# A change to a kernel

A Trainium2 kernel in Tile. Each change is traced through the code before it is run; then its result is given, and at the end why.

## The inputs

From the reference program:

~~~python
D_MODEL = 1024
BATCH = 1
SEQ = 256
DEPTH = 1
HEAD_DIM = 64
MIX_WIDTH = D_MODEL
FOX_WIDTH = MIX_WIDTH // 2
SB_WIDTH = MIX_WIDTH - FOX_WIDTH
N_FOX_HEADS = FOX_WIDTH // HEAD_DIM
N_SB_HEADS = SB_WIDTH // HEAD_DIM
IN_PROJ_WIDTH = 3 * FOX_WIDTH + 3 * SB_WIDTH + N_FOX_HEADS
Q_BLOCK = 128
N_MEM = 256
N_XATTN_HEADS = 4
XATTN_HEAD_DIM = D_MODEL // N_XATTN_HEADS
N_GROUPS = 4
EXPERTS_PER_GROUP = 4
N_EXPERTS = N_GROUPS * EXPERTS_PER_GROUP
TOP_K_IN_GROUP = 2
D_FF_EXPERT = D_MODEL // 4
EPS = 1e-6
DEPTH_2 = 2
GRID_W = 64
CTX_LEN = 256
GROUP_W = D_MODEL // N_GROUPS
A_HEADS = GROUP_W // HEAD_DIM
A_KV_HEADS = A_HEADS // 2
A_WINDOW = 128
BLK = 128
CONV_CH = GROUP_W
CONV_K = 31
C_HEADS = GROUP_W // HEAD_DIM
C_QK_DIM = HEAD_DIM // 2
C_V_DIM = HEAD_DIM
D_HEADS = GROUP_W // HEAD_DIM
NA_KH = 8
NA_KW = 16
FFN_HIDDEN = -(-8 * D_MODEL // (3 * 256)) * 256
IN_WIDTH = sum(PROJ_SIZES)
SPLIT_IDX = tuple(int(v) for v in np.cumsum(PROJ_SIZES)[:-1])
def setup_inputs(seed=0):
    out = dict(first_inputs(seed))
    for name, value in second_inputs(seed + 1).items():
        if name != "x":
            out[name + "_2"] = value
    return out
def setup_inputs(seed=0):
    import zlib
    import numpy as np
    out = dict(_drawn_inputs(seed))
    spreads = {}
    factors = {'norm_fox_out': 2.826,
     'norm_sb_out': 2.811,
     'norm_xattn': 8.0,
     'norm_mem': 8.0,
     'norm_ffn': 3.066,
     'b_router_group': 195.369,
     'b_router_expert': 6.523,
     'attn_sink_2': 34.484,
     'conv_b_2': 8.0,
     'conv_ln_g_2': 10.114,
     'conv_ln_b_2': 50.886,
     'diff_lq1_2': 8.0,
     'diff_lk1_2': 8.0,
     'diff_lq2_2': 7.302,
     'diff_lk2_2': 8.0,
     'diff_subln_g_2': 11.863,
     'na_rpb_2': 44.591,
     'norm_final': 7.928,
     'norm2_g_2': 3.949}
    for name, (base, spread) in spreads.items():
        noise = np.random.default_rng([zlib.crc32(name.encode()), seed]).standard_normal(out[name].shape)
        drawn = base * np.exp(spread * noise) if base else spread * noise
        out[name] = __import__('jax').numpy.asarray(drawn.astype(out[name].dtype))
    for name, factor in factors.items():
        out[name] = (out[name] * factor).astype(out[name].dtype)
    return out
~~~

## The kernel

This version passes the check below. Parts that the changes do not touch are left out, as marked.

~~~python
import math
import numpy as np
import concourse.bass as bass
import concourse.tile as tile
from concourse import mybir
F32 = mybir.dt.float32
F32R = mybir.dt.float32r
BF = mybir.dt.bfloat16
I32 = mybir.dt.int32
AF = mybir.ActivationFunctionType
ALU = mybir.AluOpType
AX = mybir.AxisListType
PS = bass.MemoryType.PSUM
P = 128
D = 1024
T = 256
KC = 8
NEG = -1e30
EPS = 1e-6
FF = 2816
# ... lines 21 to 26 stand in the diff
    i = np.arange(P)
    c = {}
    c["ident"] = (i[:, None] == i[None, :]).astype(np.float32)
# ... lines 30 to 52 left out
    dmask = np.tile(dm, (2, 4))
    def rope(dim):
# ... lines 55 to 64 left out
    cc, sc = rope(32)
    four = np.broadcast_to(np.array([4, 3, 2, 1], np.float32), (P, 4))
    slots = np.broadcast_to(np.arange(1, 65, dtype=np.float32), (P, 64))
    fold = (i[:, None] % 64 == np.arange(64)[None, :]).astype(np.float32)
    masks = np.concatenate([c["cmask"], c["lmask"], c["smask"], dmask], axis=1)
    adasel = (i[:, None] % 32 == np.arange(2)[None, :]).astype(np.float32)
    return np.concatenate([base, four, slots, fold, adasel, ca, sa, cc, sc, masks], axis=1)
NBASE = P * len(_CONST) + 134
NCONST = NBASE + 4 * T
# ... lines 74 to 84 left out
def _layout(inp):
# ... lines 86 to 92 left out
    def put(name, a):
        nonlocal off
        a = np.ascontiguousarray(a).reshape(P, -1)
        _SMALL[name] = (off, a.shape[1])
        off += a.shape[1]
        cols.append(a)
# ... lines 99 to 110 left out
    for l in range(2):
# ... lines 112 to 120 left out
        put(f"subln_{l}", np.tile(g["diff_subln_g_2"][l], 2))
# ... lines 122 to 130 left out
    gu = np.concatenate([g["w_exp_gate"][0], g["w_exp_up"][0]], axis=2).reshape(16, 2, 4, P, 512)
# ... lines 132 to 139 left out
    for l in range(2):
        out[f"w_ada_{l}"] = _pack(g["w_ada_2"][l], 256)
        out[f"w_in2_{l}"] = _pack(g["w_in_2"][l][:, pin], 256)
        out[f"w_out2_{l}"] = _pack(g["w_out_2"][l][pout], 256)
        out[f"w_g_{l}"] = _pack(g["w_gate_2"][l], 256)
        out[f"w_u_{l}"] = _pack(g["w_up_2"][l], 256)
# ... lines 146 to 152 stand in the diff
    def __init__(self, nc, tc, ins, out, small):
        self.nc, self.tc, self.ins, self.out, self.small_at = nc, tc, ins, out, small
        self.n_ev = 0
    cur = ""
    def mark(self, label):
        if label[:1] != "+":
            self.cur = label
        if self.marks is not None:
            self.marks.append((self.nc.next_id(), label))
    def sm(self, name, i=None, n=1):
        o, w = self.small_at[name]
        if i is None:
            return self.small[:, o:o + w]
        return self.small[:, o + i:o + i + n]
    def cst(self, name):
        i = _CONST.index(name)
        return self.const[:, i * P:(i + 1) * P]
    @staticmethod
    def kt(t, n=T):
        return t.rearrange("p (k n) -> p k n", n=n)
    def mm(self, ps, a, b, start, stop):
        self.nc.tensor.matmul(ps, a, b, start=start, stop=stop, skip_group_check=True)
    def bank(self, pool, name):
        return pool.tile([P, 512], F32, name=name)
    def act_pair(self, pool, n=KC, tag="x", w=T):
        return tuple(pool.tile([P, n, w], F32R, name=tag + s) for s in "hl")
    def evict(self, out, ps):
        self.n_ev += 1
        if self.n_ev % 2:
            self.nc.scalar.copy(out, ps)
        else:
            self.nc.vector.tensor_copy(out, ps)
    def split(self, hi, lo, src):
        self.nc.scalar.copy(hi, src)
        self.nc.vector.tensor_sub(lo, src, hi.bitcast(F32))
    def wtile(self, src, kc, cw):
        nc = self.nc
        w = []
        n = kc // 2 * cw
        for i in range(2):
            r = self.wraw.tile([P, 1024], F32, name="wraw")[:, :n]
            nc.sync.dma_start(r, src[:, i * n:i * n + n])
            hi = self.whi.tile([P, 1024], F32R, name="whi")
            lo = self.wlo.tile([P, 1024], F32R, name="wlo")
            nc.scalar.copy(hi[:, :n], r)
            nc.vector.tensor_sub(lo[:, :n], r, hi[:, :n].bitcast(F32))
            hv, lv = self.kt(hi[:, :n], cw), self.kt(lo[:, :n], cw)
            w += [(hv[:, k], lv[:, k]) for k in range(kc // 2)]
        return w
# ... lines 202 to 212 left out
        ps = self.bank(*(pool or (self.ps_mm, "mm")))
# ... lines 214 to 216 left out
        ps = self.bank(self.ps_mm, "mm")
# ... lines 218 to 222 left out
    def rstd(self, ps, inv):
        nc = self.nc
        a = self.st.tile([P, T], F32, name="rs_a")
        y = self.st.tile([P, T], F32, name="rs_y")
        u = self.st.tile([P, T], F32, name="rs_u")
        nc.scalar.activation(u, ps, AF.Ln, scale=inv, bias=self.eps)
        nc.scalar.activation(y, u, AF.Exp, scale=-0.5)
        nc.vector.tensor_scalar(a, ps, -0.5 * inv, -0.5 * EPS, op0=ALU.mult, op1=ALU.add)
        nc.vector.tensor_mul(u, a, y)
        nc.vector.tensor_mul(u, u, y)
        nc.vector.scalar_tensor_tensor(y, u, 1.5, y, op0=ALU.add, op1=ALU.mult)
        return y
    def sumsq(self, x, kc, lhs):
        nc = self.nc
        ps = self.bank(self.ps_t, "pt")[:, :T]
        for h in range(0, kc, 2):
            n = min(2, kc - h)
            sq = self.kt(self.sq.tile([P, 2 * T], F32, name="sq")[:, :n * T])
            nc.scalar.activation(sq, x[:, h:h + n], AF.Square)
            parts = [sq[:, i] for i in range(n)]
            if h + 2 < kc:
                red = self.sq.tile([P, T], F32, name="red")
                nc.vector.tensor_add(red, parts[0], parts[1])
                parts = [red]
            for i, p in enumerate(parts):
                self.mm(ps, lhs, p, h == 0 and i == 0, h + 2 >= kc and i == n - 1)
        return ps
    def norm(self, x, kc, gain, act, keep=None):
# ... lines 251 to 260 left out
    def norm_mod(self, x, gs, sh, act):
        nc = self.nc
        r = self.rstd(self.sumsq(x, KC, self.ones), 1.0 / D)
        for k in range(KC):
            y = self.yt.tile([P, T], F32, name="ym")
            hi, lo = act[0][:, k], act[1][:, k]
            nc.vector.scalar_tensor_tensor(y, x[:, k], gs(k), r, op0=ALU.mult, op1=ALU.mult)
            nc.scalar.activation(hi, y, AF.Identity, bias=sh(k))
            nc.vector.scalar_tensor_tensor(lo, y, sh(k), hi.bitcast(F32), op0=ALU.add, op1=ALU.subtract)
    def norm_out(self, x, gain):
        nc = self.nc
        r = self.rstd(self.sumsq(x, KC, self.ones), 1.0 / D)
        for k in range(KC):
            nc.vector.scalar_tensor_tensor(x[:, k], x[:, k], gain(k), r, op0=ALU.mult, op1=ALU.mult)
    def soft(self, ss, nk, sink=None, scale=1.0):
        nc = self.nc
        n = len(ss)
        nm = self.tiny.tile([P, 16], F32, name="nm")
        mx, sm, r, t = (nm[:, 4 * i:4 * i + n] for i in range(4))
        ps = []
# ... lines 281 to 298 left out
        ps = self.bank(self.ps_t, "pt")
        for j, b in enumerate(blocks):
            self.nc.tensor.transpose(ps[:, j * P:(j + 1) * P], b, self.cst("ident"))
# ... lines 302 to 315 left out
    def pv(self, po, qt, v, pT):
# ... lines 317 to 319 left out
    def run(self, stop=None):
        nc, tc = self.nc, self.tc
        from contextlib import ExitStack
        with ExitStack() as st:
# ... lines 324 to 332 left out
            self.ctx = k.tile([P, KC, T], F32, name="ctx")
            self.small = k.tile([P, self.ins["small"].shape[1]], F32, name="small")
            self.const = k.tile([P, NBASE], F32, name="const")
# ... lines 336 to 345 left out
            nc.vector.tensor_copy(self.constb[:, 0:P], self.cst("ident"))
            self.identb, self.cmask, self.lmask, self.smask = (self.constb[:, i * P:(i + 1) * P] for i in range(4))
            self.dmask = self.constb[:, 4 * P:]
            o = len(_CONST) * P
            self.four = self.const[:, o:o + 4]
            self.slots = self.const[:, o + 4:o + 68]
            self.fold = self.const[:, o + 68:o + 132]
            self.adasel = self.const[:, o + 132:o + 134]
# ... lines 354 to 387 stand in the diff
        for name, n in (("mm", 2), ("s", 3), ("t", 2), ("o", 1)):
            setattr(self, "ps_" + name, st.enter_context(self.tc.tile_pool(name=f"ps_{name}_{tag}", bufs=n, space=PS, **PSW)))
    def finish(self):
# ... lines 391 to 407 stand in the diff
        with tc.tile_pool(name="m1", bufs=1) as m:
            xn = self.act_pair(m)
            wf = self.kt(self.sm("w_f"), 8)
            pf = self.bank(self.ps_s, "s")
            def gates(h, y):
                for tt in range(2):
                    for k in range(2):
# ... lines 415 to 421 stand in the diff
            nc.scalar.activation(f[:, 1], f[:, 0], AF.Abs)
            nc.scalar.activation(f[:, 2], f[:, 1], AF.Exp, scale=-1.0)
            nc.scalar.activation(f[:, 1], f[:, 2], AF.Ln, bias=1.0)
            nc.vector.scalar_tensor_tensor(f[:, 3], f[:, 0], 0.0, f[:, 1], op0=ALU.min, op1=ALU.subtract)
            pc = self.bank(self.ps_t, "pt")
            self.mm(pc[0:8, 0:P], f[:, 3, 0:8], self.cst("tri"), True, True)
            self.mm(pc[0:8, P:2 * P], f[:, 3, 0:8], self.ones, False, False)
            self.mm(pc[0:8, P:2 * P], f[:, 3, 8:16], self.cst("tri"), False, True)
            ncT = m.tile([8, T], F32, name="ncT")
            nc.scalar.mul(ncT, pc[0:8, 0:T], -1.0)
            masks = self.wraw.tile([P, 1024], F32, name="wraw")
            nc.sync.dma_start(masks[:, 0:NMASK], self.ins["const"][:, NCONST:])
            nc.vector.tensor_copy(self.constb[:, P:], masks[:, 0:NMASK])
            oc = m.tile([P, KC, T], F32, name="oc")
            for side in range(2):
                self.mark("m1")
# ... lines 438 to 464 stand in the diff
        self.mark("fox")
        for c in range(2):
            po = self.bank(self.ps_o, "po")
            h = 4 * half + 2 * c
            for qt in range(2):
                nk = P * (qt + 1)
                ss = [self.bank(self.ps_s, "s")[:, :nk] for i in range(2)]
                for i, s in enumerate(ss):
                    bs = slice(64 * i, 64 * i + 64)
                    mm(s, q[bs, c, qt * P:qt * P + P], k[bs, c, :nk], True, False)
                for i, s in enumerate(ss):
                    mm(s, self.cst("ident")[0:8, h + i:h + i + 1].to_broadcast([8, P]), ncT[:, :nk], False, False)
                    mm(s[:, nk - P:nk], self.identb, self.cmask, False, True)
# ... lines 478 to 483 stand in the diff
        ntri = self.cst("ntri")
        self.mark("sb")
        for c in range(2):
            po = self.bank(self.ps_o, "po")
            pT = self.pt.tile([P, 2, 4, P], F32, name="pT").rearrange("p h n q -> p h (n q)")
            zs = [self.bank(self.ps_s, "s") for i in range(2)]
            for ks, qs, zc in ((0, 0, slice(0, T)), (P, P, slice(T, T + P))):
                for i, z in enumerate(zs):
                    bs = slice(64 * i, 64 * i + 64)
                    mm(z[:, zc], k[bs, c, ks:ks + P], q[bs, c, qs:T], ks == 0, False)
            for i, z in enumerate(zs):
# ... lines 495 to 500 left out
                nc.scalar.activation(a, a, AF.Ln, bias=1.0)
# ... lines 502 to 504 left out
                mm(z[:, T:384], ntri, sp[:, T:384], False, True)
                nc.scalar.activation(pT[:, i, 0:384], z[:, 0:384], AF.Exp)
            for j, w0, w1, o in ((0, 0, T, slice(0, T)), (1, T, 384, slice(P, T))):
# ... lines 508 to 518 stand in the diff
        self.mv = self.b1.tile([P, 2, D], F32, name="mv")
        for t in range(4):
            self.evict(self.mk[:, 2 * t:2 * t + 2], self.kt(self.fpair(self.wtile(self.ins["w_xkv"][t], KC, 256), mn)))
            yield
        for t in range(4):
            ps = self.tpair(self.wtile(self.ins["w_xkv"][4 + t], KC, 256), mn)
            self.evict(self.mv[:, :, t * T:(t + 1) * T], self.kt(ps))
            yield
    def xattn(self):
        nc, tc = self.nc, self.tc
        mm = self.mm
        self.mark("xa")
# ... lines 531 to 537 stand in the diff
            ox = self.act_pair(m)
            k, v = self.mk, self.mv
            self.mark("xatt")
            for h in range(4):
                pT = self.pt.tile([P, 2, 4, P], F32, name="pT").rearrange("p h n q -> p (h n q)")
                ss = [self.bank(self.ps_s, "s") for qt in range(2)]
                for qt, s in enumerate(ss):
                    for j in range(2):
                        mm(s[:, :T], q[:, 2 * h + j, qt * P:qt * P + P], k[:, 2 * h + j], j == 0, j == 1)
                ps, r = self.soft(ss, T, scale=0.0625)
                for qt, p in enumerate(ps):
                    nc.vector.tensor_scalar(p[:, :T], p[:, :T], r[:, qt:qt + 1], None, op0=ALU.mult)
                self.transp(pT[:, 0:512], [p[:, kc * P:kc * P + P] for kc in range(2) for p in ps])
                pT = self.kt(pT[:, 0:512])
                po = self.bank(self.ps_o, "po")
                for j in range(2):
# ... lines 554 to 563 stand in the diff
        nc = self.nc
        mm = self.mm
        self.mark("route")
        b1 = self.b1
        wr = self.kt(self.sm("w_router"), 20)
        ps = self.bank(self.ps_s, "s")
        self.xt = tuple(b1.tile([P, 2, D], F32R, name=nm) for nm in ("mk", "mv"))
        def use(h, y):
            for tt in range(2):
                for k in range(2):
                    mm(ps[:, tt * 20:tt * 20 + 20], y[:, k, tt * P:tt * P + P], wr[:, h + k],
                       tt == 0 and h + k == 0, h + k == KC - 1)
            pt = self.bank(self.ps_t, "pt")
            for tt in range(2):
                for k in range(2):
# ... lines 579 to 584 stand in the diff
        lg = r[:, :, 0:20]
        V.tensor_add(lg, self.kt(ps[:, 0:40], 20), self.sm("b_router").rearrange("p (o n) -> p o n", o=1).to_broadcast([P, 2, 20]))
        bc = lambda v, n=4: v.to_broadcast([P, 2, n])
# ... lines 588 to 590 left out
        def first_max(val, mx, oh, t1, t2):
            V.tensor_reduce(mx, val, axis=AX.X, op=ALU.max)
            V.tensor_tensor(t1, val, bc(mx), op=ALU.is_equal)
# ... lines 594 to 602 left out
        V.tensor_reduce(t2, t1, axis=AX.X, op=ALU.add)
# ... lines 604 to 614 left out
        V.tensor_scalar(t2, ex, 1.0, None, op0=ALU.add)
# ... lines 616 to 622 left out
        gate, sel = a(64, 16), a(80, 16)
        V.tensor_mul(cells(sel), grid(og, True), grid(o1, False))
        V.tensor_mul(cells(gate), grid(og, True), grid(t1, False))
        self.gate = b1.tile([P, 2, 16, 2], F32R, name="gate")
        V.tensor_copy(self.gate[:, :, :, 0], gate)
        V.tensor_sub(self.gate[:, :, :, 1], gate, self.gate[:, :, :, 0].bitcast(F32))
        ps = self.bank(self.ps_t, "pt")
# ... lines 630 to 641 left out
    def moe(self):
        nc, tc = self.nc, self.tc
        self.mark("moe")
        with tc.tile_pool(name="moe", bufs=1) as self.mp, tc.tile_pool(name="ps_y", bufs=1, space=PS, **PSW) as self.ps_y, \
                tc.tile_pool(name="ps_r", bufs=4, space=PS, **PSW) as self.ps_r:
            self.moe_round(0)
            most = nc.values_load(self.most[0:1, 0:1], min_val=0, max_val=T)
            with tc.If(most > 64):
                self.moe_round(1)
                with tc.If(most > 128):
                    self.moe_round(2)
                    with tc.If(most > 192):
                        self.moe_round(3)
        self.exp_tables()
    def moe_round(self, r):
        nc, mp = self.nc, self.mp
# ... lines 658 to 665 stand in the diff
            pos = mp.tile([P, 2, 16], F32, name="pos")
            V.tensor_scalar(pos, self.pos, -64.0 * r, None, op0=ALU.add)
        for tt in range(2):
            V.tensor_tensor(G[:, tt], pos[:, tt].rearrange("p (e o) -> p e o", o=1).to_broadcast([P, 16, 64]),
# ... lines 670 to 699 stand in the diff
            nc.gpsimd.tensor_copy(gd.rearrange("p t (h s) -> p t h s", h=2),
# ... lines 701 to 753 stand in the diff
            V.tensor_add(xs, xs, self.kt(yps[j]))
    def ada_prep(self):
        nc = self.nc
        c = self.sm("c")
        e = self.work.tile([P, 16], F32, name="cs_e")
        self.cs = self.keep.tile([P, KC, 32], F32, name="cs")
# ... lines 760 to 763 left out
    def ada_tiles(self):
        nc = self.nc
# ... lines 766 to 772 stand in the diff
                    raw = self.kt(self.wraw.tile([P, 1024], F32, name="wraw"))
                    nc.sync.dma_start(raw, self.kt(self.ins[f"w_ada_{l}"][t])[:, 4 * h:4 * h + 4])
                    for g in range(4):
                        mm(ps[32 * g:32 * g + 32, 0:T], self.cs[:, 4 * h + g], raw[:, g], h == 0, h == 1)
                self.evict(row, ps[:, 0:T])
                pf = self.bank(self.ps_t, "pt")
# ... lines 779 to 781 left out
                b = self.sm(f"b_ada_{l}", c0, 2)
                a = self.ada[l][t // 4][:, c0 % 8:c0 % 8 + 2]
                up = lambda v: v.rearrange("p (c o) -> p c o", o=1).to_broadcast([P, 2, 2])
                nc.vector.tensor_add(a, pf[:, 0:4].rearrange("p (c s) -> p c s", s=2), up(b))
# ... lines 786 to 791 stand in the diff
        kv = {}
        kv["ka"] = pool.tile([P, 1, T], F32, name=tag + "ka")
        kv["va"] = pool.tile([P, 2, P], F32, name=tag + "va")
        for g in "cd":
            kv["k" + g] = pool.tile([P, 2, T], F32, name=tag + "k" + g)
            kv["v" + g] = pool.tile([P, 2, T], F32, name=tag + "v" + g)
        return kv
    def ctx_chain(self):
# ... lines 800 to 815 stand in the diff
                o = res[:, 2 * t + c]
# ... lines 817 to 851 stand in the diff
        res = [(self.x, 0), (self.ctx, 1)][:2 - l]
        n = T * len(res)
        with tc.tile_pool(name=f"ffn{l}", bufs=1) as m:
            act = self.act_pair(m, w=n)
# ... lines 856 to 868 stand in the diff
                        else:
                            ps += [self.bank(pool, b) for c in range(2)]
                            self.fgemm(ps, w, act)
                    for i in range(len(pg)):
                        s = self.work.tile([P, 512], F32, name="silu")
                        nc.scalar.activation(s, pg[i], AF.Silu)
                        nc.vector.tensor_mul(s, s, pu[i])
                        k = 2 // len(pg)
                        sl = slice(cp + i * k, cp + i * k + k)
                        self.split(hh[:, sl], hl[:, sl], self.kt(s, n))
                for oc in range(8):
                    w = self.wtile(self.ins[f"w_d_{l}{hf}"][oc], nc_, P)
                    ps = self.bank(self.ps_mm, "mm")
                    self.fgemm([ps[:, :n]], w, (hh, hl))
# ... lines 883 to 904 stand in the diff
        act = streams[0][0]
        roped = streams[0][2]
        nk = T * len(kvs)
        def qproj(t, scale, which):
            q = m.tile([P, 2, T], F32, name=tag + "q", bufs=2)
            ps = self.fpair(W(t), act)
            if roped and which is not None:
                self.rope(q, ps, scale, which)
# ... lines 913 to 927 left out
        def scores(q, g, c, rows, qt, more=None):
            ss = [self.bank(self.ps_s, "s") for _ in rows]
            kc = 0 if g == "a" else c
            more = more or (lambda i: ())
# ... lines 932 to 945 left out
        acc = m.tile([P, 2, T], F32, name=tag + "acc")
        nc.vector.memset(ub[:, :, 0:15], 0.0)
        nc.vector.memset(ub[:, :, T + 15:T + 30], 0.0)
        e = self.work.tile([P, 512], F32, name="silu")
# ... lines 950 to 961 left out
        lam = m.tile([P, 8], F32, name=tag + "lam")
# ... lines 963 to 975 left out
        yield
        for c in range(2):
            po = self.bank(self.ps_o, "po")
            for qt in range(2):
                ps, r = self.soft(scores(q, "c", c, [slice(b, b + 32) for b in range(0, P, 32)], qt), nk)
                for i in range(0, 4, 2):
                    p0, p1 = ps[i][:, :nk], ps[i + 1][:, :nk]
# ... lines 983 to 993 stand in the diff
        w = W(1)
        for a, kv, rp, _ in streams:
            ps = self.fpair(w, a)
            vaf = self.work.tile([P, 512], F32, name="silu")[:, :T]
            self.evict(vaf, ps[:, T:2 * T])
            if rp:
                self.rope(kv["ka"], ps, 1.0, 0)
# ... lines 1001 to 1003 left out
        yield
        q = qproj(0, 0.125, 0)
        yield
        for c in range(2):
            po = self.bank(self.ps_o, "po")
            for qt in range(2):
                o = P * (1 - qt)
# ... lines 1011 to 1018 stand in the diff
        q = qproj(7, 0.125, None)
        yield
        vproj(9, "d")
        yield
        self.mark(tag + "LN")
        ps = self.bank(self.ps_t, "pt")
        for c in range(2):
            mm(ps[:, :T], self.ones, acc[:, c], c == 0, c == 1)
        mu = self.sq.tile([P, T], F32, name="red")
        nc.scalar.mul(mu, ps[:, :T], 1.0 / 256)
        for c in range(2):
            nc.vector.tensor_sub(acc[:, c], acc[:, c], mu)
        r = self.rstd(self.sumsq(acc, 2, self.ones), 1.0 / 256)
        for c in range(2):
            nc.vector.tensor_mul(acc[:, c], acc[:, c], r)
            nc.vector.tensor_scalar(acc[:, c], acc[:, c], self.sm(f"conv_ln_g_{l}", c), self.sm(f"conv_ln_b_{l}", c),
# ... lines 1035 to 1055 stand in the diff
        nc.scalar.activation(out, out, AF.Exp)
        nc.scalar.activation(out, out, AF.Ln, bias=1.0)
        nc.scalar.activation(out, out, AF.Exp, scale=-1.0)
def kernel(**inputs):
    import concourse.bacc as _bacc
    from concourse.bass_utils import run_bass_kernel_spmd as _run
    arrays = _layout(inputs)
    nc = _bacc.Bacc("TRN2", target_bir_lowering=False, num_devices=1, dynamic_dma_scratch_size=1024)
    ins = {k: nc.dram_tensor(f"in_{k}", v.shape, mybir.dt.from_np(v.dtype), kind="ExternalInput").ap() for k, v in arrays.items()}
# ... lines 1065 to 1071 left out
~~~

## The check

Each version is built for the chip and then run in the instruction-level simulator with its race detector on. The run must end, and the outputs must be finite and agree with the reference within bounds. A version can fail by a data race, a semaphore race, a deadlock, NaN or inf, wrong values, a read of memory that it has not written, or a refusal by the build. The simulator fills memory that was never written with NaN and refuses most reads of bytes that still belong to an earlier tile. Tile gives a tile its slot at its first write; tiles of one tag take their slots in the order in which the code first writes them, while other ready work may be reordered; a deadlock over slots is found when the kernel is built.

## Change 1, to the kernel above

~~~diff
--- before.py
+++ after.py
@@ -21,6 +21,9 @@
 NF = FF // P
 LATE = 1500
 PSW = dict(reuse_waits="tile")
+PLAN = {"n0": "aaaa", "q00": "a", "k00": "a", "v00": "ammmmm", "q01": "a", "k01": "a", "v01": "ammmmm", "q10": "a", "k10": "a", "v10": "acc",
+        "q11": "a", "k11": "a", "v11": "acc", "o": "aa", "x": "cc", "h3": "cccc", "r": "ccccc", "n1": "aa", "y0": "aaaa",
+        "y0.13": "aaaaaaaaaa", "F0": "aaaa", "F0.4": "aa", "F0.8": "aa", "y1": "aaaaaa"}
 FSPLIT = (((0, 8), (8, 8), (16, 6)), ((0, 12), (12, 10)))
 _CONST = ["ident", "ntri", "tri", "perm_a", "perm_c", "blk64"]
 def _constants():
@@ -146,7 +149,7 @@
         for i, (c0, n) in enumerate(FSPLIT[l]):
             out[f"w_d_{l}{i}"] = _pack(g["w_down_2"][l][c0 * P:(c0 + n) * P], P)
         b = g["na_rpb_2"][l][:, dr, dc]
-        out[f"rpb_{l}"] = np.ascontiguousarray(b.reshape(4, 2, P, T).transpose(2, 0, 1, 3)).reshape(P, 8 * T)
+        out[f"rpb_{l}"] = np.ascontiguousarray(b.reshape(2, 2, 2, P, T).transpose(3, 0, 2, 1, 4)).reshape(P, 8 * T)
     return out
 class Net:
     marks = None
@@ -354,34 +357,36 @@
             self.ada = [[k.tile([P, KC, 2], F32, name=f"ada{l}{i}") for i in range(6)] for l in range(2)]
             self.exp_tables()
             self.ada_prep()
-            self.gens = {"ada": self.ada_tiles()}
-            with tc.tile_pool(name="b1", bufs=1) as self.b1:
-                with ExitStack() as ps:
-                    self.cc = ps.enter_context(tc.tile_pool(name="cc", bufs=1))
-                    self.psum(ps, "a")
-                    self.gens["mem"] = self.mem_kv()
-                    self.gens["ctx"] = self.ctx_chain()
-                    self.mixer1()
-                    if stop == "mix":
+            self.gens = {"a": self.ada_tiles()}
+            with tc.tile_pool(name="cc", bufs=1) as self.cc:
+                with tc.tile_pool(name="b1", bufs=1) as self.b1:
+                    with ExitStack() as ps:
+                        self.psum(ps, "a")
+                        self.gens["m"] = self.mem_kv()
+                        self.gens["c"] = self.ctx_chain()
+                        self.mixer1()
+                        if stop == "mix":
+                            return self.finish()
+                        self.xattn()
+                        if stop == "xattn":
+                            return self.finish()
+                        self.route()
+                    self.moe()
+                    if stop == "moe":
                         return self.finish()
-                    self.xattn()
-                    if stop == "xattn":
-                        return self.finish()
-                    self.route()
-                    self.run_all("ctx")
-                self.moe()
-                if stop == "moe":
-                    return self.finish()
-            self.psum(st, "b")
-            self.rp = pool("rope", 1)
-            self.rope_t = self.rp.tile([P, 4, T], F32, name="rope_t")
-            nc.sync.dma_start(self.rope_t, self.kt(self.ins["const"][:, NBASE:NCONST]))
-            self.norm_out(self.x, lambda c: self.sm("norm_final", c))
-            self.fill("ada", 5)
-            for l in range(2):
-                self.layer(l, stop)
-                if stop and stop.startswith(f"l{l}"):
-                    return self.finish()
+                self.psum(st, "b")
+                self.norm_out(self.x, lambda c: self.sm("norm_final", c))
+                self.at("n1")
+                self.mix(0)
+            if stop == "l0mix":
+                return self.finish()
+            self.ffn(0)
+            if stop == "l0x":
+                return self.finish()
+            self.mix(1)
+            if stop == "l1mix":
+                return self.finish()
+            self.ffn(1)
             self.norm_out(self.x, lambda c: self.sm("final_g", c))
             self.finish()
     def psum(self, st, tag):
@@ -391,17 +396,14 @@
         self.nc.sync.dma_start(self.kt(self.out), self.x)
     def exp_tables(self):
         self.nc.scalar.preload_act_table_set("natural_log_exp_and_others")
-    def fill(self, name, n):
-        g = self.gens[name]
-        self.mark("+" + name)
-        for _ in range(n):
-            try:
-                next(g)
-            except StopIteration:
-                break
+    def at(self, site):
+        for g in PLAN.get(site, ""):
+            self.fill(g, 1)
+    def fill(self, g, n=10 ** 6):
+        self.mark({"a": "+ada", "m": "+mem", "c": "+ctx"}[g])
+        for _, _ in zip(range(n), self.gens[g]):
+            pass
         self.mark(self.cur)
-    def run_all(self, name):
-        self.fill(name, 10 ** 6)
     def mixer1(self):
         nc, tc = self.nc, self.tc
         self.mark("m1")
@@ -415,7 +417,7 @@
                         self.mm(pf[:, tt * 8:tt * 8 + 8], y[:, k, tt * P:tt * P + P], wf[:, h + k],
                                 tt == 0 and h + k == 0, h + k == KC - 1)
             self.norm(self.x, KC, lambda c: self.sm("norm_mix", c), xn, gates)
-            self.fill("ada", 4)
+            self.at("n0")
             f = m.tile([P, 4, 16], F32, name="f")
             for tt in range(2):
                 nc.vector.tensor_add(f[:, 0, tt * 8:tt * 8 + 8], pf[:, tt * 8:tt * 8 + 8], self.sm("b_forget"))
@@ -438,27 +440,28 @@
                 W = lambda i: self.wtile(self.ins["w_in"][side * 6 + i], KC, 256)
                 for half in range(2):
                     q, kk, v = (m.tile([P, 2, T], F32, name=nm, bufs=2) for nm in "qkv")
+                    sh = f"{side}{half}"
                     nc.scalar.mul(q, self.kt(self.fpair(W(half), xn)), 0.125)
-                    self.fill("ada", 1)
+                    self.at("q" + sh)
                     self.evict(kk, self.kt(self.fpair(W(2 + half), xn)))
-                    self.fill("ada", 1)
+                    self.at("k" + sh)
                     self.evict(v, self.kt(self.tpair(W(4 + half), xn)))
-                    self.fill("ada", 1)
-                    self.fill(*(("ctx", 3) if side else ("mem", 5)))
+                    self.at("v" + sh)
                     (self.fox if side == 0 else self.stick)(q, kk, v, oc[:, side * 4:side * 4 + 4], ncT, half)
-            self.fill("ctx", 2)
+            self.fill("m")
             self.mark("m1out")
             mx = self.act_pair(m)
             for side in range(2):
                 s = slice(side * 4, side * 4 + 4)
                 self.norm(oc[:, s], 4, lambda c: self.sm("norm_out", side * 4 + c), (mx[0][:, s], mx[1][:, s]))
-            self.fill("ada", 2)
+            self.at("o")
             self.proj_add("w_out", mx)
     def proj_add(self, name, act):
         for t in range(4):
             ps = self.fpair(self.wtile(self.ins[name][t], KC, 256), act)
             xs = self.x[:, 2 * t:2 * t + 2]
             self.nc.vector.tensor_add(xs, xs, self.kt(ps))
+            self.at(f"{name}{t}")
     def fox(self, q, k, v, oc, ncT, half):
         nc = self.nc
         mm = self.mm
@@ -478,6 +481,7 @@
                 pT = self.weigh(*self.soft(ss, nk), qt + 1)
                 self.pv(po, qt, [[v[:, j, c * P + b:c * P + b + 64] for b in (0, 64)] for j in range(qt + 1)], pT)
             self.evict(oc[:, 2 * half + c], po[:, 0:T])
+            self.at(f"f{half}{c}")
     def stick(self, q, k, v, oc, ncT, half):
         nc = self.nc
         mm = self.mm
@@ -508,11 +512,12 @@
                 for i in range(2):
                     mm(po[64 * i:64 * i + 64, o], v[:, j, c * P + 64 * i:c * P + 64 * i + 64], pT[:, i, w0:w1], j == 0, j == 1)
             self.evict(oc[:, 2 * half + c], po[:, 0:T])
+            self.at(f"s{half}{c}")
     def mem_kv(self):
         nc = self.nc
         mem = self.b1.tile([P, KC, T], F32, name="mk")
         nc.sync.dma_start(mem, self.kt(self.ins["mem"]))
-        mn = self.act_pair(self.b1, tag="f")
+        mn = self.act_pair(self.cc, tag="f")
         self.norm(mem, KC, lambda c: self.sm("norm_mem", c), mn)
         yield
         self.mk = self.b1.tile([P, KC, T], F32, name="mk")
@@ -531,7 +536,7 @@
         with tc.tile_pool(name="xa", bufs=1) as m:
             xn = self.act_pair(m)
             self.norm(self.x, KC, lambda c: self.sm("norm_xattn", c), xn)
-            self.fill("ctx", 2)
+            self.at("x")
             q = m.tile([P, KC, T], F32, name="q")
             for t in range(4):
                 self.evict(q[:, 2 * t:2 * t + 2], self.kt(self.fpair(self.wtile(self.ins["w_xq"][t], KC, 256), xn)))
@@ -554,10 +559,8 @@
                     for kc in range(2):
                         mm(po[:, j * T:(j + 1) * T], v[:, kc, h * T + j * P:h * T + j * P + P], pT[:, kc], j == 0 and kc == 0, kc == 1)
                 s = slice(2 * h, 2 * h + 2)
-                o = self.kt(self.work.tile([P, 512], F32, name="silu"))
-                self.evict(o, self.kt(po))
-                self.split(ox[0][:, s], ox[1][:, s], o)
-            self.fill("ctx", 4)
+                self.split(ox[0][:, s], ox[1][:, s], self.kt(po))
+                self.at(f"h{h}")
             self.mark("xo")
             self.proj_add("w_xo", ox)
     def route(self):
@@ -579,6 +582,7 @@
                     nc.tensor.transpose(pt[:, tt * T + k * P:tt * T + k * P + P], y[:, k, tt * P:tt * P + P], self.cst("ident"))
             self.split(self.xt[0][:, :, h * P:h * P + T], self.xt[1][:, :, h * P:h * P + T], self.kt(pt))
         self.norm(self.x, KC, lambda c: self.sm("norm_ffn", c), None, use)
+        self.at("r")
         V = nc.vector
         r = b1.tile([P, 2, 128], F32, name="route")
         a = lambda o, n=4: r[:, :, o:o + n]
@@ -658,8 +662,6 @@
         mm = self.mm
         V = nc.vector
         rot = lambda: self.bank(self.ps_r, "r")
-        ident = mp.tile([P, P], F32R, name="identr")
-        V.tensor_copy(ident, self.cst("ident"))
         G = mp.tile([P, 2, 16, 64], F32R, name="G")
         pos = self.pos
         if r:
@@ -670,30 +672,33 @@
                             self.slots.rearrange("p (o s) -> p o s", o=1).to_broadcast([P, 16, 64]), op=ALU.is_equal)
         yps = [self.bank(self.ps_y, f"y{j}") for j in range(4)]
         gs = mp.tile([P, 16], F32, name="gs")
+        def raws(src):
+            out = []
+            for i in range(2):
+                raw = self.wraw.tile([P, 1024], F32, name="wraw")
+                nc.sync.dma_start(raw, src[:, i * 1024:i * 1024 + 1024])
+                out.append(raw)
+            return out
         def gather(g):
-            pool, nms = (self.b1, ("fh", "fl")) if g % 2 == 0 else (mp, ("xg0", "xg1"))
-            out = []
-            for half in range(2):
-                xg = pool.tile([P, 4, 512], F32R, name=nms[half])
-                for k in range(4):
-                    ps = rot()
-                    c = (4 * half + k) * P
+            xg = mp.tile([P, KC, T], F32, name="xg", bufs=2)
+            for k in range(0, KC, 2):
+                ps = rot()
+                for i in range(2):
+                    c = (k + i) * P
                     for hl in range(2):
                         for tt in range(2):
-                            mm(ps[:, hl * T:hl * T + T], self.xt[hl][:, tt, c:c + P], G[:, tt, 4 * g:4 * g + 4],
-                               hl == 0 and tt == 0, tt == 1)
-                    self.evict(xg[:, k].rearrange("p (e h s) -> p h e s", e=4, h=2), ps.rearrange("p (h e s) -> p h e s", h=2, e=4))
-                out += [xg[:, k].rearrange("p (e c) -> p e c", e=4) for k in range(4)]
-            return out
+                            mm(ps[:, i * T:i * T + T], self.xt[hl][:, tt, c:c + P], G[:, tt, 4 * g:4 * g + 4],
+                               i == 0 and hl == 0 and tt == 0, hl == 1 and tt == 1)
+                self.evict(xg[:, k:k + 2], self.kt(ps))
+            return xg
         def up(e, xg):
-            e4 = e % 4
             pg = rot()
-            w = self.wtile(self.ins["w_egu"][e, 0], 4, 512) + self.wtile(self.ins["w_egu"][e, 1], 4, 512)
-            for k, (wh, wl) in enumerate(w):
-                mm(pg, xg[k][:, e4], wh, k == 0, False)
-                mm(pg, xg[k][:, e4], wl, False, k == KC - 1)
+            w = raws(self.ins["w_egu"][e, 0]) + raws(self.ins["w_egu"][e, 1])
+            for k in range(KC):
+                h = 64 * (k % 2)
+                mm(pg[h:h + 64], xg[:, k, (e % 4) * 64:(e % 4) * 64 + 64], self.kt(w[k // 2], 512)[:, k % 2], k < 2, k >= KC - 2)
             gu = self.work.tile([P, 512], F32, name="silu")
-            nc.scalar.copy(gu, pg)
+            self.evict(gu, pg)
             return gu
         def mid(e, gu):
             gd = mp.tile([P, 2, P], F32R, name="gd", bufs=2)
@@ -701,53 +706,53 @@
                                   G[:, :, e].bitcast(F32).rearrange("p t (o s) -> p t o s", o=1).to_broadcast([P, 2, 2, 64]))
             pS = rot()
             for tt in range(2):
-                mm(pS[:, tt * P:tt * P + P], gd[:, tt], ident, tt == 0, True)
-                mm(pS[:, T:T + 2], gd[:, tt], self.gate[:, tt, e], False, tt == 1)
+                nc.tensor.transpose(pS[:, tt * P:tt * P + P], gd[:, tt].bitcast(F32), self.cst("ident"))
+            for tt in range(2):
+                mm(pS[:, T:T + 2], gd[:, tt], self.gate[:, tt, e], tt == 0, tt == 1)
             S = mp.tile([P, T], F32R, name="S", bufs=2)
             self.evict(S, pS[:, 0:T])
             V.tensor_reduce(gs[:, e:e + 1], pS[:, T:T + 2], axis=AX.X, op=ALU.add)
             pt = rot()
             for c in range(4):
-                mm(pt[:, c * 64:c * 64 + 64], gu[:, c * P:c * P + P], self.fold, c == 0, True)
-            s = mp.tile([P, P], F32, name="sl", bufs=2)
-            hid = mp.tile([P, 2, 2, 64], F32R, name="hid", bufs=2)
-            nc.scalar.activation(s, pt[:, 0:P], AF.Silu)
-            V.tensor_mul(s, s, pt[:, P:2 * P])
-            self.split(hid[:, :, 0], hid[:, :, 1], self.kt(s, 64))
+                nc.tensor.transpose(pt[:, c * P:c * P + P], gu[:, c * P:c * P + P], self.cst("ident"))
+            pv = pt.rearrange("p (c h s) -> p c h s", h=2, s=64)
+            half = mp.tile([P, 4, 64], F32, name="half")
+            s = mp.tile([P, 4, 64], F32, name="sl")
+            nc.scalar.copy(half, pv[:, :, 0])
+            V.tensor_add(s, half, pv[:, :, 1])
+            hid = mp.tile([P, 2, 64], F32, name="hid", bufs=2)
+            nc.scalar.activation(hid, s[:, 0:2], AF.Silu)
+            V.tensor_mul(hid, hid, s[:, 2:4])
             return S, hid
         def down(e, hid):
-            w = self.wtile(self.ins["w_ed"][e], 2, D)
-            out = []
-            for half in range(2):
-                hs = slice(half * 512, half * 512 + 512)
-                pd = rot()
-                for c, (wh, wl) in enumerate(w):
-                    hc = hid[:, c].rearrange("p h s -> p (h s)")
-                    mm(pd, hc, wh[:, hs], c == 0, False)
-                    mm(pd, hc, wl[:, hs], False, c == 1)
-                oh = mp.tile([P, 512], F32R, name="oh", bufs=2)
-                ol = mp.tile([P, 512], F32R, name="ol", bufs=2)
-                nc.scalar.mul(oh, pd, gs[:, e:e + 1])
-                V.scalar_tensor_tensor(ol, pd, gs[:, e:e + 1], oh.bitcast(F32), op0=ALU.mult, op1=ALU.subtract)
-                out.append((oh, ol))
-            return out
+            w = raws(self.ins["w_ed"][e])
+            pd = rot()
+            for c in range(2):
+                for h in range(2):
+                    mm(pd[64 * h:64 * h + 64], hid[:, c], w[c][:, h * 512:h * 512 + 512], c == 0, c == 1)
+            oh = mp.tile([P, 512], F32R, name="oh", bufs=2)
+            ol = mp.tile([P, 512], F32R, name="ol", bufs=2)
+            nc.scalar.mul(oh, pd, gs[:, e:e + 1])
+            V.scalar_tensor_tensor(ol, pd, gs[:, e:e + 1], oh.bitcast(F32), op0=ALU.mult, op1=ALU.subtract)
+            return oh, ol
         def scatter(e, S, out):
-            for half, (oh, ol) in enumerate(out):
-                for k in range(4):
-                    y = yps[2 * half + k // 2][:, (k % 2) * T:(k % 2) * T + T]
-                    mm(y, oh[:, k * P:k * P + P], S, e == 0 and k % 2 == 0, False)
-                    mm(y, ol[:, k * P:k * P + P], S, False, e == 15)
+            for k in range(4):
+                for i, o in enumerate(out):
+                    for h in range(2):
+                        hs = slice(64 * h, 64 * h + 64)
+                        mm(yps[2 * h + k // 2][:, (k % 2) * T:(k % 2) * T + T], o[hs, k * P:k * P + P], S[hs],
+                           e == 0 and k % 2 == 0 and i == 0, e == 15 and i == 1)
         xg, gus, mids = {0: gather(0)}, {}, {}
-        for e in range(18):
+        for e in range(17):
             if e < 16:
                 gus[e] = up(e, xg[e // 4])
-            if 1 <= e <= 16:
+            if e:
                 out = down(e - 1, mids[e - 1][1])
             if e < 16:
                 if e % 4 == 1 and e < 12:
                     xg[e // 4 + 1] = gather(e // 4 + 1)
                 mids[e] = mid(e, gus[e])
-            if 1 <= e <= 16:
+            if e:
                 scatter(e - 1, mids[e - 1][0], out)
         for j in range(4):
             xs = self.x[:, 2 * j:2 * j + 2]
@@ -766,7 +771,6 @@
         mm = self.mm
         for l in range(2):
             for t in range(24):
-                yield
                 ps = self.bank(self.ps_mm, "mm")
                 row = self.work.tile([P, T], F32, name="adarow", bufs=1)
                 for h in range(2):
@@ -786,6 +790,7 @@
                 if t // 4 in (1, 4):
                     g = self.sm(f"norm{1 if t // 4 == 1 else 2}_{l}", c0 % 8, 2)
                     nc.vector.scalar_tensor_tensor(a, a, 1.0, up(g), op0=ALU.add, op1=ALU.mult)
+                yield
     def ad(self, l, which, s):
         return lambda c: self.ada[l][which][:, c, s:s + 1]
     def kv_tiles(self, pool, tag):
@@ -800,16 +805,16 @@
         self.kvc = self.kv_tiles(self.keep, "c")
         nc = self.nc
         nc.sync.dma_start(self.ctx, self.kt(self.ins["ctx"]))
-        act = self.act_pair(self.b1, tag="f")
+        act = self.act_pair(self.cc, tag="f")
         self.norm_mod(self.ctx, self.ad(0, 1, 1), self.ad(0, 0, 1), act)
         yield
         ycat = self.cc.tile([P, KC, T], F32, name="ycat")
-        yield from self.mixer2(0, self.cc, [(act, self.kvc, False, True)], [self.kvc], ycat, "+")
-        mx = self.act_pair(self.b1, tag="f")
-        yield from self.out2(0, ycat, mx, self.ctx, 1)
-    def out2(self, l, ycat, mx, res, s):
+        yield from self.mixer2(0, self.cc, [(act, self.kvc, False, True)], [self.kvc], lambda k, n, v: self.evict(ycat[:, k:k + n], v), "+")
+        mx = self.act_pair(self.cc, tag="f")
         for k in range(0, KC, 2):
             self.split(mx[0][:, k:k + 2], mx[1][:, k:k + 2], ycat[:, k:k + 2])
+        yield from self.out2(0, mx, self.ctx, 1)
+    def out2(self, l, mx, res, s):
         for t in range(4):
             ps = self.fpair(self.wtile(self.ins[f"w_out2_{l}"][t], KC, 256), mx)
             for c in range(2):
@@ -817,35 +822,31 @@
                 self.nc.vector.scalar_tensor_tensor(o, ps[:, c * T:(c + 1) * T], self.ad(l, 2, s)(2 * t + c), o,
                                                     op0=ALU.mult, op1=ALU.add)
             yield
-    def layer(self, l, stop):
+    def mix(self, l):
         nc, tc = self.nc, self.tc
         self.mark("n1")
         with tc.tile_pool(name=f"l{l}", bufs=1) as lp:
+            self.rope_t = lp.tile([P, 4, T], F32, name="rope_t")
+            nc.sync.dma_start(self.rope_t, self.kt(self.ins["const"][:, NBASE:NCONST]))
+            act = self.act_pair(lp)
+            self.norm_mod(self.x, self.ad(l, 1, 0), self.ad(l, 0, 0), act)
+            kvx = self.kv_tiles(lp, "x")
+            streams = [(act, kvx, True, True)]
+            if l:
+                act_c = self.act_pair(lp, tag="c")
+                self.norm_mod(self.ctx, self.ad(l, 1, 1), self.ad(l, 0, 1), act_c)
+                self.kvc = self.kv_tiles(self.keep, "c")
+                streams += [(act_c, self.kvc, False, False)]
+            self.at(f"y{l}")
+            mx = self.act_pair(lp, tag="m")
+            put = lambda k, n, v: self.split(mx[0][:, k:k + n], mx[1][:, k:k + n], v)
+            for i, _ in enumerate(self.mixer2(l, lp, streams, [kvx, self.kvc], put, "")):
+                self.at(f"y{l}.{i}")
+            self.mark("wout2")
+            for i, _ in enumerate(self.out2(l, mx, self.x, 0)):
+                self.at(f"w{l}.{i}")
             if l == 0:
-                act = self.act_pair(lp)
-                self.norm_mod(self.x, self.ad(l, 1, 0), self.ad(l, 0, 0), act)
-                kvx = self.kv_tiles(lp, "x")
-                streams = [(act, kvx, True, True)]
-            else:
-                act = self.act_pair(lp)
-                act_c = self.act_pair(lp, tag="c")
-                self.norm_mod(self.x, self.ad(l, 1, 0), self.ad(l, 0, 0), act)
-                self.norm_mod(self.ctx, self.ad(l, 1, 1), self.ad(l, 0, 1), act_c)
-                kvx = self.kv_tiles(lp, "x")
-                self.kvc = self.kv_tiles(self.keep, "c")
-                streams = [(act, kvx, True, True), (act_c, self.kvc, False, False)]
-            self.fill("ada", 4)
-            ycat = lp.tile([P, KC, T], F32, name="ycat")
-            for _ in self.mixer2(l, lp, streams, [kvx, self.kvc], ycat, ""):
-                pass
-            self.fill("ada", 10)
-            self.mark("wout2")
-            mx = self.act_pair(lp)
-            for _ in self.out2(l, ycat, mx, self.x, 0):
-                pass
-        if stop == f"l{l}mix":
-            return
-        self.ffn(l)
+                self.fill("c")
     def ffn(self, l):
         nc, tc = self.nc, self.tc
         self.mark("ffn")
@@ -856,13 +857,14 @@
             for r, s in res:
                 ts = slice(s * T, s * T + T)
                 self.norm_mod(r, self.ad(l, 4, s), self.ad(l, 3, s), (act[0][:, :, ts], act[1][:, :, ts]))
-            self.fill("ada", 4)
+            self.at(f"F{l}")
             for hf, (c0, nc_) in enumerate(FSPLIT[l]):
                 hh, hl = self.act_pair(m, FSPLIT[l][0][1], "h", n)
                 for cp in range(0, nc_, 2):
                     t = (c0 + cp) // 2
                     pg, pu = [], []
                     for ps, nm, pool, b in ((pg, "w_g", self.ps_mm, "mm"), (pu, "w_u", self.ps_s, "s")):
+                        self.at(f"F{l}.{t}" if nm == "w_g" else "")
                         w = self.wtile(self.ins[f"{nm}_{l}"][t], KC, 256)
                         if n == T:
                             ps.append(self.fpair(w, act, (pool, b)))
@@ -883,22 +885,20 @@
                     for r, s in res:
                         o = r[:, oc]
                         nc.vector.scalar_tensor_tensor(o, ps[:, s * T:s * T + T], self.ad(l, 5, s)(oc), o, op0=ALU.mult, op1=ALU.add)
-                if l == 0:
-                    self.fill("ada", 2)
         self.exp_tables()
     def rope(self, dst, ps, scale, which):
         nc = self.nc
         nch = dst.shape[1]
         n = nch * T
         cos, sin = (self.rope_t[:, i:i + 1].to_broadcast([P, nch, T]) for i in (2 * which, 2 * which + 1))
-        raw = self.rp.tile([P, 512], F32, name="rope", bufs=2)[:, :n]
+        raw = self.work.tile([P, 512], F32, name="silu")[:, :n]
         nc.scalar.mul(raw, ps[:, :n], scale)
         pr = self.bank(self.ps_t, "pt")
         self.mm(pr[:, :n], self.cst("perm_c" if which else "perm_a"), raw, True, True)
         nc.vector.tensor_mul(dst, self.kt(raw), cos)
         nc.vector.tensor_mul(self.kt(raw), self.kt(pr[:, :n]), sin)
         nc.vector.tensor_add(dst, dst, self.kt(raw))
-    def mixer2(self, l, m, streams, kvs, ycat, tag):
+    def mixer2(self, l, m, streams, kvs, put, tag):
         nc = self.nc
         mm = self.mm
         W = lambda t: self.wtile(self.ins[f"w_in2_{l}"][t], KC, 256)
@@ -983,11 +983,12 @@
                     nc.vector.tensor_scalar(p1, p1, r[:, i + 1:i + 2], lam[:, 2:3], op0=ALU.mult, op1=ALU.mult)
                     nc.vector.scalar_tensor_tensor(p0, p0, r[:, i:i + 1], p1, op0=ALU.mult, op1=ALU.subtract)
                 self.pv(po, qt, values("c", c), self.weigh(ps[0::2], None, nk // P))
-                yield
-            o = ycat[:, 4 + c]
-            self.evict(o, po[:, 0:T])
-            rr = self.rstd(self.sumsq(ycat[:, 4 + c:5 + c], 1, self.cst("blk64")), 1.0 / 64)
-            nc.vector.scalar_tensor_tensor(o, o, lam[:, 3:4], rr, op0=ALU.mult, op1=ALU.mult)
+            o = self.kt(self.yt.tile([P, T], F32, name="ym"))
+            self.evict(o, self.kt(po[:, 0:T]))
+            rr = self.rstd(self.sumsq(o, 1, self.cst("blk64")), 1.0 / 64)
+            nc.vector.scalar_tensor_tensor(o[:, 0], o[:, 0], lam[:, 3:4], rr, op0=ALU.mult, op1=ALU.mult)
+            put(4 + c, 1, o)
+            yield
         self.mark(tag + "A")
         sink = m.tile([P, 4], F32, name=tag + "sink")
         nc.vector.tensor_scalar(sink, self.sm(f"sink_{l}"), -1.0, None, op0=ALU.mult)
@@ -1011,8 +1012,8 @@
                 more = (lambda i: [(slice(o, o + P), self.identb, self.lmask if qt else self.cmask)]) if roped else None
                 ps, r = self.soft(scores(q, "a", c, heads, qt, more), nk, (self.sm(f"sink_{l}")[:, c::2], sink[:, c::2]))
                 self.pv(po, qt, values("a", c), self.weigh(ps, r, nk // P))
-                yield
-            self.evict(ycat[:, c], po[:, 0:T])
+            put(c, 1, self.kt(po[:, 0:T]))
+            yield
         self.mark(tag + "D")
         kproj(8, "d", None)
         yield
@@ -1035,21 +1036,21 @@
                                     op0=ALU.mult, op1=ALU.add)
         e = self.work.tile([P, 512], F32, name="silu")
         self.sigmoid(e, acc.rearrange("p c t -> p (c t)"))
-        nc.vector.tensor_mul(ycat[:, 2:4], acc, self.kt(e))
+        nc.vector.tensor_mul(acc, acc, self.kt(e))
+        put(2, 2, acc)
         self.mark(tag + "D")
         for c in range(2):
             po = self.bank(self.ps_o, "po")
-            if roped:
-                bias = m.tile([P, 4, T], F32, name="bias")
-                nc.sync.dma_start(bias, self.kt(self.ins[f"rpb_{l}"])[:, 4 * c:4 * c + 4])
             for qt in range(2):
                 more = None
                 if roped:
-                    more = lambda i: [(slice(0, T), self.cst("ident"), bias[:, 2 * i + qt]), (slice(0, T), self.identb, self.dmask)]
+                    bias = m.tile([P, 2, T], F32, name="bias")
+                    nc.sync.dma_start(bias, self.kt(self.ins[f"rpb_{l}"])[:, 4 * c + 2 * qt:4 * c + 2 * qt + 2])
+                    more = lambda i: [(slice(0, T), self.cst("ident"), bias[:, i]), (slice(0, T), self.identb, self.dmask)]
                 ps, r = self.soft(scores(q, "d", c, heads, qt, more), nk)
                 self.pv(po, qt, values("d", c), self.weigh(ps, r, nk // P))
-                yield
-            self.evict(ycat[:, 6 + c], po[:, 0:T])
+            put(6 + c, 1, self.kt(po[:, 0:T]))
+            yield
     def sigmoid(self, out, x):
         nc = self.nc
         nc.vector.tensor_scalar(out, x, -1.0, 40.0, op0=ALU.mult, op1=ALU.min)
~~~

### Trace

**Step 1. Inventory, in diff order.**
- `PLAN` maps sites to generator letters.
- `rpb_{l}` gets a new layout order.
- `run`: pool `cc` now encloses `b1`, `moe` and `mix(0)`; `psum(st, "b")` opens inside `cc`; pool `rope` is gone.
- `fill`/`at` replace `fill`/`run_all`.
- `mixer1`, `proj_add`, `fox`, `stick`: fill sites only.
- `mem_kv`: tags `fh`/`fl` move to `cc`.
- `xattn`: `po` is split straight from PSUM; `route` gains `at("r")`.
- `moe_round`: raw fp32 weights, `xg` [P,8,256] bufs 2, column-tiled `pg`/`pd`, transposes in `mid`, row-tiled scatter.
- `ada_tiles`: the yield moves to the end.
- `ctx_chain`, `out2`, `mix`: callback `put`, pair `mh`/`ml`.
- `rope`: scratch comes from `work` tag `silu`.
- `mixer2`: `o` in `yt`, fewer yields, bias [P,2,T] per `qt`.

**Step 2. Fill counts.** `zip(range(n), self.gens[g])` asks the range first, so `fill(g, 1)` takes exactly one item. Are modulation tiles ready before their reads? The letters `a` add up to: n0 4, four triples to 16, o 18, n1 20, y0 24, y0.13 34, F0 38, F0.4 40, F0.8 42, y1 48. The generator makes 2*24 = 48. The first `c` comes at v10, after 13 tiles; `ada[0][0..1]` need 8. `ffn(0)` needs 24 and has them. `mix(1)` norms need 32 and have 42; `ffn(1)` needs 48.

**Step 3. Does site y0.13 occur?** It needs 14 yields of `mixer2`. The printed ones are: after `lam` 1, C loop 2, `va` 1, qproj 1, A loop 2, D k/q/v 3, D loop 2, together 12. Lines 950-961 and the other omitted ranges hold the rest. The `c` letters (2+2+2+4+5 = 15) are the norm plus 14 of the yields, and `fill("c")` takes whatever is left, the split and `out2` included. The total of 48 needs at least 14, though the deciding lines are unseen.

**Step 4. `mem_kv` and the shared `f` tags.** It yields 1+4+4 = 9 times; v00 and v01 give 10 calls, so it is finished before the first `c` at v10. The context `act` then takes `fh`/`fl` after every reader of `mn` is traced. The later `mx` in the same tags is first written after the context's last projection. The old `gather` used `fh`/`fl` in `b1`; the new one uses `xg`, so it does not contend with `act` for a slot.

**Step 5. PSUM tiles held across fills.** In `route`, the logits bank of `ps_s` (3 slots) is live during `at("r")`. Can that close a slot cycle? Its reader `V.tensor_add(lg, ...)` needs only the logits and `small`, so its release does not depend on the context work. The D scores take two `s` banks. `po` is no longer held over a yield in the printed loops, because each yield follows `put`.

**Step 6. `gather`.** For k=0: i=0, hl=0, tt=0 has start and clears the bank; three more matmuls accumulate columns 0-255. i=1 starts on clear bits, overwrites, then accumulates. The last trip k=6 fills chunks 6 and 7. `xg[:, k:k+2]` and `kt(ps)` are both [P,2,256]. gather(2) at e=5 reuses the slot of group 0, last read at e=3.

**Step 7. `up`.** `raws` yields four tiles of two 512-column chunks; `w[k // 2]` with `k % 2` matches. k=0 writes partitions 0-63 with start, k=1 writes 64-127 with start. The Trainium skill's PSUM page says the clear covers only the written quadrants, so the halves do not disturb each other. k=6 and 7 stop. Both operands are F32. If `wraw` has few slots, the matmuls on `w[0]` need no later tile, so DMAs proceed.

**Step 8. `mid`.** `gd` holds the 64 slots twice. Two transposes fill columns 0-255, then the gate matmul tt=0 has start and clears bits without touching data; tt=1 accumulates. Four transposes of `gu` fill `pt` with (c, half, slot). `half` copies half 0, and `tensor_add(s, half, pv[:, :, 1])` has one PSUM input, which is legal. c=0,1 are gate features, c=2,3 up features; `hid` is [P,2,64].

**Step 9. `down` and scatter.** `pd[64h:]` gets output columns 512h onward; c=0 starts each half. `gs` is present on both halves since `gd` is doubled. Scatter takes K=64 rows at 0 or 64. Could two row tiles write one bank together, which the skill's PSUM page calls a collision? h=0 uses `yps[0]`, `yps[1]`; h=1 uses `yps[2]`, `yps[3]`: `yps[2 * h + k // 2]` keeps them apart. At e=0, k=0, i=0 starts; k=1 overwrites on clear bits. Chunk 4h+k lands in bank 2h+k//2, as `x[:, 2j:2j+2]` reads it. Operands `oh`, `ol`, `S` are all F32R. Banks: 4+4 = 8.

**Step 10. `rope` on tag `silu`.** `vaf` holds a `silu` slot while `rope` asks for another, and its reader needs a later `pt`. With one slot, `pr` would wait on `raw`, `raw` on `vaf`, `vaf` on a `pt` after `pr`: a cycle. The pool's own `bufs` is left out, but `adarow` overrides it with `bufs=1`, which indicates a larger default. Two slots break the cycle.

**Step 11. Bias.** `reshape(2,2,2,P,T).transpose(3,0,2,1,4)` orders (P, c, qt, i, T), index 4c+2qt+i. The DMA slice 4c+2qt of length 2 and `bias[:, i]` match head 2c+i.

**Step 12. `put`, C output, `xattn`.** Chunks 4, 5, 0, 1, 2-3, 6, 7 cover all eight before `out2`. `o` is [P,1,T]; `sumsq(o, 1, ...)` takes one square, with start and stop. `split` from `po` reads one PSUM input on DVE, and that read follows the ACT copy through `hi`.

**Step 13. Space and pool order.** `cc` is about 32 KiB (f 16, ycat 8, q 4, acc 2, ub about 2). New `moe`: 32 + `b1` 17.5 + `mp` 39 = 89 KiB; `mix(0)`: 32 + 56 = 88. The old `mixer1` was 16 + 33.5 + 37 = 87. Growth is about 2 KiB; the total cannot be formed from the printed lines. `cc` closes while the PSUM "b" pools stay open; in SBUF it is still the top pool, as `lp` has closed. The Trainium skill does not say more about this.

**Step 14. Weighing.** No printed line gives a certain fault. The riskiest new access is the row-tiled scatter, closed by `yps[2 * h + k // 2]`. Residual risks are the unseen space total, the unseen yields and pool closing order. The forecast is a pass.

Verdict before the run: it passes the check (chance of passing: 77 in 100).

### Result

The version passed the check.

## Why change 1 passed

A near version read memory that it had not written, or went out of bounds:

~~~text
RuntimeError: Attempt to read data for sbuf tensor ada15_113 (id: 24) accessed memory that's uninitialized
~~~

From that version to this one:

~~~diff
--- before.py
+++ after.py
@@ -772,5 +772,4 @@
         for l in range(2):
             for t in range(24):
-                yield
                 ps = self.bank(self.ps_mm, "mm")
                 row = self.work.tile([P, T], F32, name="adarow", bufs=1)
@@ -792,4 +791,5 @@
                     g = self.sm(f"norm{1 if t // 4 == 1 else 2}_{l}", c0 % 8, 2)
                     nc.vector.scalar_tensor_tensor(a, a, 1.0, up(g), op0=ALU.add, op1=ALU.mult)
+                yield
     def ad(self, l, which, s):
         return lambda c: self.ada[l][which][:, c, s:s + 1]
~~~

The pass depends on an exact count. `ada_tiles` makes 2 * 24 = 48 tiles, and the `a` letters of `PLAN` also add up to 48: 4 + 12 + 2 + 2 + 4 + 10 + 4 + 2 + 2 + 6. No final `fill("a")` catches a remainder, so every call must finish one tile. The `yield` after the last `tensor_add` or `scalar_tensor_tensor` into `a` makes it so.

In the near version the `yield` stood at the head of the loop. The first `next` then made nothing, and 48 calls completed 47 tiles. The missing tile is `l` = 1, `t` = 23, which writes columns 6 and 7 of `self.ada[1][5]`. That tile is named `ada15`, as in the message, and `ffn(1)` reads it through `self.ad(l, 5, s)(oc)` at `oc` = 6.

The earlier passing kernel had the head `yield` too. Its fixed `fill("ada", ...)` calls asked for more than 49 steps, and that surplus protected it.

The deciding rule, that each column must be written before it is read, comes from the code's counts and the message.

On a chip. No chip run of this version is shown, and a pass in the simulator leaves that open.

The trace in hindsight. The forecast was right. Step 2 decided it: one item per `fill(g, 1)`, letters adding up to 48, and 48 tiles from the generator. It did not spell out that the moved `yield` is what makes 48 calls enough. Step 3 rested on left-out lines for 14 yields; the pass settles that `y0.13` is reached, since without its ten letters only 38 tiles exist. Step 10 guessed the slots of `work` from `adarow`; the pass shows that no slot cycle arises. The space total and pool closing order of step 13 are settled for the build.

To carry over. When fixed fills of a generator are replaced by a plan with no surplus and no final drain, count calls against items, and check whether the first `next` does work or only reaches a `yield` at the loop head.
